# A change to a kernel

A Trainium2 kernel in raw Bass. Each change is traced through the code before it is run; then its result is given, and at the end why.

## The inputs

From the reference program:

~~~python
D_MODEL = 1024
BATCH = 1
SEQ = 256
DEPTH = 2
PLE_DIM = 256
R_HEADS = 4
R_DK = 64
R_DV = 128
R_CHUNK = 128
ROPE_BASE = 10000.0
M_HEADS = 4
M_DK = 64
M_DV = 128
M_CHUNK = 64
M_CONV = 4
AB_MIX = R_HEADS * R_DV + M_HEADS * M_DV
AB_SIZES = (R_HEADS * R_DK, R_HEADS * R_DK, R_HEADS * R_DV, R_HEADS * R_DV,
            M_HEADS * M_DK, M_HEADS * M_DK, M_HEADS * M_DV, M_HEADS * M_DV,
            M_HEADS, M_HEADS)
AB_COLS = sum(AB_SIZES)
N_HEADS = 16
N_KV_GROUPS = 2
HEAD_DIM = 64
CMP_BLOCK = 32
CMP_STRIDE = 16
CMP_HIDDEN = 256
SLC_BLOCK = 64
N_SELECT = 16
WINDOW = 512
Q_BLOCK = 128
NSA_SIZES = (N_HEADS * HEAD_DIM,) + (N_KV_GROUPS * HEAD_DIM,) * 6 + (N_HEADS * 3,)
NSA_COLS = sum(NSA_SIZES)
D_FF = 2816
FFN_CONV = 3
NEG = -1e30
BIG = 1e30
EPS = 1e-6
GRID_W = 64
CTX_LEN = 256
N_EVEN = (DEPTH + 1) // 2
N_ODD = DEPTH // 2
FOURIER_GROUPS = 4
FOURIER_GROUP_DIM = 128
FOURIER_WIDTH = FOURIER_GROUPS * FOURIER_GROUP_DIM
CONV_GROUPS = 4
CONV_WIDTH = 512
def setup_inputs(seed=0):
    out = dict(first_inputs(seed))
    for name, value in second_inputs(seed + 1).items():
        if name != "x":
            out[name + "_2"] = value
    return out
def setup_inputs(seed=0):
    import zlib
    import numpy as np
    out = dict(_drawn_inputs(seed))
    spreads = {}
    factors = {'ab_conv_b': 4.736,
     'ab_ret_norm_g': 5.344,
     'ab_ig_b': 8.0,
     'ab_m_norm_g': 5.768,
     'nsa_norm_g': 7.436,
     'nsa_q_norm_g': 8.0,
     'nsa_k_norm_g': 8.0,
     'nsa_cmp_pos_k': 8.0,
     'nsa_gate_b': 6.603,
     'ffn_norm_g': 2.882,
     'ffn_conv_b': 4.158,
     'ple_norm_g': 4.304,
     'ple_gate_norm_g': 8.0,
     'ctx_2': 13.323,
     'b_mod_2': 5.339,
     'norm_mix_g_2': 7.407,
     'norm_ffn_g_2': 36.559,
     'q_norm_g_2': 64.0,
     'k_norm_g_2': 64.0,
     'sink_logit_2': 8.0,
     'b_router_g_2': 57.612,
     'b_router_e_2': 64.0,
     'nsa_cmp_pos_v': 5.985,
     'c_ctx_2': 2.701}
    for name, (base, spread) in spreads.items():
        noise = np.random.default_rng([zlib.crc32(name.encode()), seed]).standard_normal(out[name].shape)
        drawn = base * np.exp(spread * noise) if base else spread * noise
        out[name] = __import__('jax').numpy.asarray(drawn.astype(out[name].dtype))
    for name, factor in factors.items():
        out[name] = (out[name] * factor).astype(out[name].dtype)
    return out
~~~

## The kernel

This version passes the check below. Parts that the changes do not touch are left out, as marked.

~~~python
from contextlib import ExitStack
import numpy as np
import concourse.bass as bass
from concourse import mybir
F32 = mybir.dt.float32
I32 = mybir.dt.int32
U32 = mybir.dt.uint32
ALU = mybir.AluOpType
ACT = mybir.ActivationFunctionType
AXX = mybir.AxisListType.X
P = 128
D = 1024
T = 256
KC = D // P
# ... lines 15 to 18 left out
NC_CMP = (T - 32) // 16 + 1
# ... lines 20 to 25 stand in the diff
def constant_table():
    entries = []
    def add(name, a):
        a = np.asarray(a, np.float64)
        full = np.zeros((P, a.shape[1]))
        full[:a.shape[0]] = a
        entries.append((name, full))
# ... lines 33 to 71 left out
    add("cmp_own", (r[:, None] // NC_CMP == np.arange(8)[None, :]))
    add("cmp_sum", (i[:, None] % 32 == np.arange(30)[None, :]) | (i[:, None] % 32 == 30))
# ... lines 74 to 84 stand in the diff
        return len(late) + (0 if name[:4] in ("deca", "head") else 1 if name.startswith("dft") else 2)
    entries.sort(key=lambda e: place(e[0]))
    at, o = {}, 0
    for name, full in entries:
        at[name] = (o, full.shape[1])
        o += full.shape[1]
    return np.concatenate([full for _, full in entries], 1).astype(np.float32), at
CONST, CONST_AT = constant_table()
# ... lines 93 to 101 left out
    at, cols, o = {}, [], 0
# ... lines 103 to 119 left out
    every = lambda v: np.broadcast_to(v.reshape(1, -1), (P, v.size))
# ... lines 121 to 124 left out
        full = np.zeros((P, v.shape[1]), np.float32)
        full[:v.shape[0]] = v
        at[name] = (o, v.shape[1])
# ... lines 128 to 132 left out
        self.name, self.sem, self.eng, self.table, self.n = name, sem, eng, table, 0
    def step(self, instr, *keys):
        instr.then_inc(self.sem, 1)
        self.n += 1
        for k in keys:
            assert (self.name, k) not in self.table or self.table[self.name, k] == self.n, k
            self.table[self.name, k] = self.n
        return instr
    def settle(self):
        self.eng.wait_ge(self.sem, self.n)
def build_program(nc, a, out, table, PARAM_AT, stop=None):
    ctx = ExitStack()
    with ctx:
        def sb(name, cols, dt=F32):
            return ctx.enter_context(nc.sbuf_tensor(name, [P, cols], dt))
        def sem(name):
            return ctx.enter_context(nc.semaphore(name))
        X = sb("resid", 4 * D)[:, :].rearrange("p (t d) -> p t d", t=4)
        HTF = sb("normed_t", KC * 512)[:, :]
        HT = HTF.rearrange("p (k t) -> p k t", k=KC)
        XS = sb("scaled", 2 * D)[:, :].rearrange("p (t d) -> p t d", t=2)
        ring = sb("ring", RING * 4096)
        CST = sb("consts", CONST_AT["decay0"][0] + 7760)
        Z = sb("arena", 12288)
        GB = sb("rows_bcast", 2 * D)[:, :].rearrange("p (t d) -> p t d", t=2)
# ... lines 158 to 161 left out
        PS = ctx.enter_context(nc.psum_tensor("psum", [P, 8, 512], F32))
        slots = [ring[:, i * 4096:(i + 1) * 4096] for i in range(RING)]
        sems = {n: sem(f"{n}_done") for n in ("pe", "act", "dve", "pool")}
# ... lines 165 to 170 left out
        def cst(name, rows=P):
            o, n = CONST_AT[name]
            return CST[0:rows, o:o + n]
        ident = cst("ident")
        def upto(who, key):
            return table.get((who, key), 1)
        def wait(eng, who, key):
            eng.wait_ge(sems[who], upto(who, key))
# ... lines 179 to 189 left out
        on = lambda st: stop is None or order.index(st) <= order.index(stop)
# ... lines 191 to 274 left out
        counts, last = [0] * RING, [None] * RING
# ... lines 276 to 283 left out
        def W(name):
# ... lines 285 to 291 stand in the diff
        modc_loaded = [sem(f"mod_columns{i}_loaded") for i in range(2)]
        gates_written = [sem(f"gate_rows{i}_written") for i in range(2)]
        gate_loaded = [sem(f"gate{j}_loaded") for j in range(4)]
        block = ctx.enter_context(nc.Block())
        def freed(eng, tile):
            wait(eng, "dve" if tile.startswith("mod") else "pe", tile + ".used")
# ... lines 298 to 374 left out
        def norm_dve(dv, p, name, tiles, g, shift=None, scaled=()):
# ... lines 376 to 380 left out
        def norm_columns(dv, p, name, tiles, g, shift=None):
# ... lines 382 to 413 left out
        def rows(te, name, t, bank, reader, n=512, c0=0, src=None, tag=None, last=False, kc=KC, k0=0, within=(-1, None)):
# ... lines 415 to 481 left out
            def gate_rows():
                pe.wait_ge(consts_loaded, 16)
                pe.wait_ge(sems["act"], upto("act", "ab.parts"))
                for j in range(2):
                    m = pe.matmul(PS[0:4, 2, 256 * j:256 * j + 256], cst("gate_sum")[:, 4 * j:4 * j + 4], GPART, start=True, stop=True)
                p.step(m, "ab.fsel")
# ... lines 488 to 689 left out
                def add(out, x, which, *key):
                    cut = (lambda w: w.rearrange("p (h e) -> p h e", h=2)) if len(out.shape) == 3 else lambda w: w
                    p.step(dv.tensor_tensor(out, cut(x), cut(ab_product(nm, which)), ALU.add), *key)
# ... lines 693 to 753 left out
            p.step(dv.tensor_tensor_scan(LN, cst("ones", 4), lf, 0.0, ALU.mult, ALU.add))
# ... lines 755 to 1240 left out
        NST = Z[:, 11862:12102]
# ... lines 1242 to 1713 left out
        EY = Z[:, 8192:12288].rearrange("p (c t) -> p c t", c=8)
# ... lines 1715 to 2276 left out
        XSF = XS.rearrange("p t d -> p (t d)")
        HS, HP = XSF[:, 1024:1536], XSF[:, 1536:2048]
        DEAD = CST[:, CONST_AT["decay0"][0]:][:, 0:7760]
        ROUTER = PRM[:, 0:288].rearrange("p (k n) -> p k n", k=8)
        TOKEN_IN = DEAD[:, 7680:7744].rearrange("p (c t) -> p c t", c=PAIRS)
        SLOT_GATE = DEAD[:, 7744:7760]
# ... lines 2283 to 2289 left out
        class Experts:
            def __init__(self, layer, nt, following):
                self.l, self.nt, self.following = layer, nt, following
# ... lines 2293 to 2299 stand in the diff
                self.router_in = s("router_loaded")
                self.xm_written = s("inputs_written")
                self.over_row_made = s("over_row_made")
# ... lines 2303 to 2309 stand in the diff
                self.t1, self.m1, self.t2, self.m2 = s("over_rows_turned"), s("over_hidden_ready"), s("over_hidden_turned"), s("over_block_ready")
# ... lines 2311 to 2320 left out
                rest = DEAD[:, 2944:3584]
# ... lines 2322 to 2335 stand in the diff
                self.w_loaded = [s(f"weights{i}_loaded") for i in range(self.ns)]
# ... lines 2337 to 2343 stand in the diff
                self.OXM = own[4].rearrange("p (t n) -> p t n", t=4)
                self.OS = Z[:, 0:CAP * nt].rearrange("p (t r) -> p t r", t=nt)
                self.ohit = Z[:, 256:256 + 2 * CAP * nt].rearrange("p (t k r) -> p t k r", t=nt, k=2)
# ... lines 2347 to 2362 stand in the diff
                self.G2 = q(5, 4 * nt).rearrange("p (t g) -> p t g", t=nt)
# ... lines 2364 to 2370 stand in the diff
                for part in self.slots[self.tile(c, q, h) % self.ns]:
# ... lines 2372 to 2374 left out
            EARLY = (0, 512, 2048, 4096)
# ... lines 2376 to 2381 left out
            def load_early(self, sp, n, part):
                i, q = n % self.ns, (n - self.ns) // self.lanes
                sp.wait_ge(sems["pe"], upto("pe", f"{self.L}.hid{2 * q + 1}.0" + (f".{part}" if part < 2 else "")))
                cols = slice(self.EARLY[part], self.EARLY[part + 1])
# ... lines 2386 to 2437 left out
            def sp(self, sp, tiles):
# ... lines 2439 to 2447 left out
                for i, (name, parts) in enumerate(tiles[:4]):
                    sp.wait_ge(sems["pe"], upto("pe", self.done_with(self.last_in(self.homes.index(f"own{i}")))))
# ... lines 2450 to 2458 stand in the diff
# ... lines 2459 to 2466 left out
            def pe_turn(self, te, c):
                pe, p, L, b = te.eng, te.p, self.L, c % 2
                pe.wait_ge(self.rows_in[b], 16 * (c // 2) + 16 * b)
# ... lines 2470 to 2479 stand in the diff
# ... lines 2480 to 2489 left out
            def pe_hidden(self, te, c, q, between=None):
                pe, p, L = te.eng, te.p, self.L
                self.loaded(pe, c, q)
                if q == 0:
# ... lines 2494 to 2499 stand in the diff
                    for h in range(self.lanes):
# ... lines 2501 to 2509 left out
            def pe_out(self, te, c):
# ... lines 2511 to 2516 left out
                for j in range(4):
# ... lines 2518 to 2531 stand in the diff
                            m = pe.matmul(PS[r, 6 + n, :], self.HGT[:, j, r], self.weights(c, 2, h, D * j + 512 * n, 512),
# ... lines 2533 to 2535 left out
                if ending:
                    product(0, (0, 1, 2, 3))
                    self.pe_combine(te, c, (0, 1))
                    pe.wait_ge(self.last_parts[0], 16 * self.lanes)
# ... lines 2540 to 2552 left out
            def pe_combine(self, te, c, part):
                pe, p, L = te.eng, te.p, self.L
# ... lines 2555 to 2569 stand in the diff
# ... lines 2570 to 2575 left out
            def pe(self, te):
# ... lines 2577 to 2622 left out
# ... lines 2623 to 2632 stand in the diff
                for b in range(4):
                    wait(pe, *te.banks[b])
                self.pe_first(te)
                te.banks = {}
                def lists():
                    pe.wait_ge(sems["dve"], upto("dve", f"{L}.hot"))
# ... lines 2639 to 2645 left out
                for c in range(self.groups):
# ... lines 2647 to 2652 stand in the diff
                    self.pe_hidden(te, c, 1)
                    late = self.nt == 2 and c == 0
                    if c + 1 < self.groups and not late:
# ... lines 2656 to 2676 stand in the diff
# ... lines 2677 to 2712 left out
# ... lines 2713 to 2721 stand in the diff
            def act(self, ac, p, after):
# ... lines 2723 to 2743 left out
                for c in range(self.groups):
# ... lines 2745 to 2748 left out
                    late = self.nt == 2 and c == 0
# ... lines 2750 to 2752 left out
# ... lines 2753 to 2759 stand in the diff
# ... lines 2760 to 2785 left out
            def dve_xt(self, dv, p, c):
# ... lines 2787 to 2793 stand in the diff
# ... lines 2794 to 2797 left out
                if nt == 4:
# ... lines 2799 to 2805 stand in the diff
                iota = cst("iota")[:, 0:NE]
# ... lines 2807 to 2833 left out
                per_choice = lambda table_: table_.to_broadcast([P, nt, 2, NE])
# ... lines 2835 to 2842 stand in the diff
                                            numbers.rearrange("p t n -> p (t n)").unsqueeze(2).unsqueeze(3).to_broadcast(every),
                                            number_in_slot.unsqueeze(1).to_broadcast(every), ALU.is_equal)
                p.step(dv.tensor_tensor(self.OHT, self.OH, cst("token")[:, 0:nt].unsqueeze(2).unsqueeze(3).to_broadcast([P, nt, 2, NE]), ALU.mult))
                dv.wait_ge(sems["pe"], upto("pe", f"{L}.rank"))
                rank = PS[:, 4, 0:32 * nt].rearrange("p (t e) -> p t e", t=nt)
                do(dv.tensor_tensor(self.FIRST, rank[:, :, 0:self.lanes], self.CT[:, 0:nt, 0:self.lanes], ALU.mult))
                p.step(in_slots(self.SEL, self.FIRST), f"{L}.sel")
# ... lines 2850 to 2861 stand in the diff
# ... lines 2862 to 2866 left out
                do(dv.tensor_tensor(self.GW[:, :, 1:2], self.tmp.unsqueeze(2), self.g0.unsqueeze(2), ALU.mult))
# ... lines 2868 to 2913 stand in the diff
                    late = self.nt == 2 and c == 0
                    if c + 1 < self.groups and not late:
                        self.dve_xt(dv, p, c + 1)
                    if c == 0:
# ... lines 2918 to 2952 stand in the diff
                        dv.wait_ge(self.selected, 6 * j + 5)
                        for d in range(2):
                            dv.tensor_tensor(OSG[:, 0:nt, d, :], otg[:, :, 0, :], otg[:, :, 1, :], ALU.add).then_inc(self.selected, 1)
# ... lines 2956 to 2959 left out
                        for i, (t, h) in enumerate(self.units):
                            dv.wait_ge(self.made, 2 * nt * j + i + 1)
                            cols = slice(512 * h, 512 * h + 512)
                            dv.tensor_tensor(self.OUT, PS[:, (5, 0)[i % 2], :], GB[:, t // 2, cols], ALU.mult).then_inc(self.added, 1)
                            dv.wait_ge(self.added, 4 * nt * j + 2 * i + 1)
                            dv.tensor_tensor(X[:, t, cols], X[:, t, cols], self.OUT, ALU.add).then_inc(self.added, 1)
# ... lines 2966 to 2971 left out
# ... lines 2972 to 2981 stand in the diff
                L = self.L
                for t in range(self.nt):
                    po.wait_ge(sems["act"], upto("act", f"{L}.xm{t}0"))
                    po.wait_ge(sems["act"], upto("act", f"{L}.xm{t}1"))
                    po.dma_start(xm_dram[P * t:P * t + P, :], XM[:, t, :]).then_inc(self.xm_written, 16)
                po.wait_ge(sems["dve"], upto("dve", f"{L}.list"))
                po.wait_ge(self.xm_written, 16 * self.nt)
# ... lines 2989 to 2993 left out
        def gate_rows(po, j, layer, v):
            for r in range(2 - layer):
                po.dma_start(GB[:, r, :], mod_dram[layer, r:r + 1, D * v:D * v + D].to_broadcast([P, D])).then_inc(gate_loaded[j], 16)
        @block.sync
        def _(sp):
# ... lines 2999 to 3013 left out
            for n in range(2):
                for t in range(2):
                    sp.wait_ge(sems["dve"], upto("dve", (f"moe1.x{t}" if n else "moe1.left") if on("out") else "end"))
                    cols = slice(512 * n, 512 * n + 512)
# ... lines 3018 to 3020 left out
        def _(po):
            p = Progress("pool", sems["pool"], po, table)
            po.wait_ge(sems["pe"], upto("pe", "ab.v.used"))
            for i in range(2):
                po.dma_start(GB[:, i, :], a["ple_norm_g"][i:i + 1, :].to_broadcast([P, D])).then_inc(emb_sem[i], 16)
            if on("mod"):
                mod_columns_pool(po, 0)
                mod_columns_pool(po, 1)
                for i in range(2):
                    po.wait_ge(gates_written[i], 16 * 4)
                po.wait_ge(sems["pe"], upto("pe", "em.b.used"))
# ... lines 3032 to 3038 stand in the diff
                gate_rows(po, 2, 1, 2)
            if on("out"):
                po.wait_ge(sems["dve"], upto("dve", "at.res11"))
# ... lines 3042 to 3146 left out
~~~

## The check

Each version is built for the chip and then run in the instruction-level simulator with its race detector on. The run must end, and the outputs must be finite and agree with the reference within bounds. A version can fail by a data race, a semaphore race, a deadlock, NaN or inf, wrong values, a read of memory that it has not written, or a refusal by the build. The simulator fills memory that was never written with NaN and refuses most reads of bytes that still belong to an earlier tile. The race detector takes semaphore waits and drains, with what follows from them, as order. Queue order serves between TensorE's matmuls and transposes, except in the row-tile case below; on another engine it does not order a compute instruction's write after an earlier compute instruction's read, whatever the distance. It also counts as data races, when nothing orders them, two engines on one PSUM bank and 32-partition quadrant, reads included; two matmuls from different row tiles of one tiling mode into one bank and quadrant; and two Pool instructions in which different Q7 cores both read or both write the same 16 partitions, the cores being counted from each operand's start partition. A wait on an engine's compute instruction covers its earlier compute instructions. Most reads of SBUF or PSUM bytes last written under another tensor's name are refused, padding included.

## Change 1, to the kernel above

~~~diff
--- before.py
+++ after.py
@@ -20,6 +20,7 @@
 NE = 32
 FE = 512
 CAP = 64
+ROOM = 32
 RING = 5
 PAIRS = NE // 2
 NO_TOKEN = 16384
@@ -74,11 +75,12 @@
     add("gate_sum", i[:, None] % 32 == np.arange(8)[None, :])
     add("up_to", (i[:, None] <= i[None, :]))
     add("iota", np.broadcast_to(np.arange(P), (P, P)))
-    rank = np.arange(CAP)
-    slot = (rank % 16) * 4 + 2 * ((rank >> 5 ^ rank >> 3) & 1) + ((rank >> 4 ^ rank >> 2) & 1)
-    add("number_in_slot", np.broadcast_to(np.argsort(slot) + 1, (P, CAP)))
+    number = np.full((2, 2, ROOM), -1.0)
+    number[0, 0] = number[1, 1] = (8 * np.arange(4)[None, :] + np.arange(8)[:, None] + 1).reshape(ROOM)
+    add("number_in_slot", np.broadcast_to(number.reshape(1, 2 * CAP), (P, 2 * CAP)))
+    add("slot_base", NO_TOKEN - 2 * P * (i[:, None] // ROOM % 2) - P * np.arange(2)[None, :])
     add("token", i[:, None] + P * np.arange(4)[None, :] - NO_TOKEN)
-    late = ("ident", "eps", "ones", "up_to", "iota", "number_in_slot", "token", "axcos0", "axsin0", "band0", "axcos1", "axsin1", "band1")
+    late = ("ident", "eps", "ones", "up_to", "iota", "number_in_slot", "slot_base", "token", "axcos0", "axsin0", "band0", "axcos1", "axsin1", "band1")
     def place(name):
         if name in late:
             return late.index(name)
@@ -285,7 +287,7 @@
             return slots[slot_of[name]]
         mod_dram = nc.dram_tensor("mod_rows", (2, 2, 6 * D), F32, kind="Internal").ap()
         xm_dram = nc.dram_tensor("expert_inputs", (4 * P, D), F32, kind="Internal").ap()
-        OVF, EIDX = sb("overflow_blocks", 20, I32), sb("expert_index", 32, U32)
+        OVF, EIDX = sb("overflow_blocks", 36, I32), sb("expert_index", 32, U32)
         GWK = sb("choice_gates", 8)
         LIST = sb("token_of_slot", PAIRS, I32)
         rows_written = [sem(f"mod_rows{i}_written") for i in range(2)]
@@ -2293,7 +2295,8 @@
                 self.lanes = 2 if nt == 4 else 4
                 self.cap, self.groups = P // self.lanes, NE // self.lanes
                 self.tiles = 3 * NE
-                self.over_row = cst("iota") if nt == 4 else DEAD[:, 3456:3456 + CAP]
+                self.blocks = 8 * nt
+                self.over_row = DEAD[:, 1024:1024 + CAP] if nt == 4 else DEAD[:, 3456:3456 + CAP]
                 L = f"moe{layer}"
                 self.L = L
                 s = lambda n: sem(f"{L}_{n}")
@@ -2303,7 +2306,6 @@
                 self.last_parts = [s(f"last_part{i}_loaded") for i in range(1 if nt == 4 else 2)]
                 self.rows_in = [s(f"rows_in{b}") for b in range(2)]
                 self.units = [(t, n) for g in range(nt // 2) for n in range(2) for t in (2 * g, 2 * g + 1)]
-                self.free = "yx" if nt == 2 else "yc"
                 self.unit_bank = [(5, 0, 1)[i % 3] for i in range(2 * nt)]
                 self.selected = s("over_selection_steps")
                 self.picked, self.xa = s("over_rows_picked"), s("over_rows_copied")
@@ -2322,14 +2324,14 @@
                 if nt == 4:
                     self.homes = ["free", "own0", "own1", "own2", "own4", "own3", "top", "mid", "normed"]
                     self.slots = [DEAD[:, 3584:7680], own[0], own[1], own[2], own[4], own[3], top, mid, HTF]
-                    self.YW = [DEAD[:, 0:1024], DEAD[:, 1024:2048]]
-                    self.turned, self.hidden_t, self.pick_at = DEAD[:, 2048:3072], XSF[:, 0:512], DEAD[:, 3072:3584]
+                    self.YW = DEAD[:, 0:1024]
+                    self.turned, self.hidden_t, self.pick_at = DEAD[:, 2048:3072], XSF[:, 0:512], DEAD[:, 3072:3328]
                 else:
                     at_tables = CST[:, CONST_AT["axcos0"][0]:][:, 0:4096]
                     self.homes = ["free", "own0", "own1", "own2", "mid", "top", "tables", "own3", "parts", "own4", "normed"]
                     parts = [X[:, 2:4, :].rearrange("p t d -> p (t d)"), GB[:, 1, :], Z[:, 2048:3072]]
                     self.slots = [DEAD[:, 3584:7680], own[0], own[1], own[2], mid, top, at_tables, own[3], parts, own[4], HTF]
-                    self.YW = [XSF[:, 0:1024], XSF[:, 272:400]]
+                    self.YW = XSF[:, 0:1024]
                     self.turned, self.hidden_t, self.pick_at = Z[:, 3072:4096], rest[:, 0:512], PRM[:, 290:546]
                 self.ns = len(self.slots)
                 self.slots = [v if h == "parts" else [v] for h, v in zip(self.homes, self.slots)]
@@ -2337,7 +2339,7 @@
                 four = lambda v: v.rearrange("p (j r) -> p j r", j=4)
                 self.XT = [[four(v[:, 0:512]), four(v[:, 512:1024])] for v in (self.turned, Z[:, 3072:4096])]
                 self.HGT = four(self.hidden_t)
-                self.PICK = self.pick_at.rearrange("p (t n) -> p t n", t=nt)
+                self.PICK = self.pick_at.rearrange("p (t n) -> p t n", t=2)
                 over = self.turned if nt == 4 else own[0]
                 self.OTG, self.OSL, self.OUT = self.hidden_t, over[:, 0:512], over[:, 512:1024]
                 self.o_slots = [mid, top, HTF]
@@ -2347,16 +2349,19 @@
                 R = XSF[:, 0:1024]
                 self.LG = R[:, 0:36 * nt].rearrange("p (t n) -> p t n", t=nt)
                 self.OH = R[:, 144:144 + 64 * nt].rearrange("p (t k e) -> p t k e", t=nt, k=2)
-                self.CT = R[:, 400:400 + 32 * (nt + 1)].rearrange("p (t e) -> p t e", t=nt + 1)
-                self.CNT, self.EX, self.END, self.STA = [R[:, 656 + 32 * i:688 + 32 * i] for i in range(4)]
-                self.OHW = self.YW[1][:, 0:64 * nt].rearrange("p (t k e) -> p t k e", t=nt, k=2)
-                self.FIRST = R[:, 560:560 + self.lanes * nt].rearrange("p (t h) -> p t h", t=nt)
+                self.halves = nt // 2
+                self.CT = R[:, 400:400 + 32 * (nt + self.halves)].rearrange("p (t e) -> p t e", e=NE)
+                self.FIRST = R[:, 592:592 + self.lanes * nt].rearrange("p (t h) -> p t h", t=nt)
+                by_half = lambda o: R[:, o:o + NE * self.halves].rearrange("p (h e) -> p h e", e=NE)
+                self.CNT, self.EXH, self.STA = by_half(608), by_half(672), by_half(800)
+                self.EX, self.END = R[:, 736:768], R[:, 768:800]
+                self.OHW = (DEAD[:, 3328:3584] if nt == 4 else XSF[:, 272:400]).rearrange("p (t k e) -> p t k e", t=nt, k=2)
                 self.SEL = XSF[:, 1280:1280 + P * nt].rearrange("p (t h r) -> p t h r", t=nt, h=self.lanes)
                 self.TM = SM[:, 256:256 + 64 * nt].rearrange("p (t k e) -> p t k e", t=nt, k=2)
-                self.M8 = R[:, 784:784 + 8 * nt].rearrange("p (t n) -> p t n", t=nt)
-                self.IF = R[:, 816:816 + 8 * nt].rearrange("p (t n) -> p t n", t=nt)
+                self.M8 = R[:, 864:864 + 8 * nt].rearrange("p (t n) -> p t n", t=nt)
+                self.IF = R[:, 896:896 + 8 * nt].rearrange("p (t n) -> p t n", t=nt)
                 self.OHT = XSF[:, 1024:1024 + 64 * nt].rearrange("p (t k e) -> p t k e", t=nt, k=2)
-                self.HR = (self.YW[0] if nt == 4 else rest)[:, 0:2 * self.cap * nt].rearrange("p (t k r) -> p t k r", t=nt, k=2)
+                self.HR = (self.YW if nt == 4 else rest)[:, 0:2 * self.cap * nt].rearrange("p (t k r) -> p t k r", t=nt, k=2)
                 q = lambda i, n: SM[:, 512 + 16 * i:512 + 16 * i + n]
                 self.gm, self.gv, self.g0, self.tmp = [q(i, nt) for i in range(4)]
                 self.GO = q(4, 4 * nt).rearrange("p (t g) -> p t g", t=nt)
@@ -2364,7 +2369,7 @@
                 self.GW = q(6, 2 * nt).rearrange("p (t k) -> p t k", t=nt)
                 self.rk, self.qq, self.st, self.sl_, self.ov = [q(i, 2 * nt).rearrange("p (t k) -> p t k", t=nt) for i in range(7, 12)]
                 self.EC = SM[0:1, 256:768].rearrange("p (j e) -> p j e", j=16)
-                self.EO = R[0:1, 848:868]
+                self.EO = R[0:1, 928:964]
             def tile(self, c, q, h):
                 return self.lanes * (3 * c + q) + h
             def weights(self, c, q, h, o, n):
@@ -2450,9 +2455,13 @@
                     load_tile(sp, name, parts)
                 sp.wait_ge(sems["dve"], upto("dve", self.L + ".over"))
                 sp.wait_ge(sems["pe"], upto("pe", f"{self.L}.out1.{self.groups - 1}"))
-                n = sp.value_load(OVF[0:1, 16:17], min_val=0, max_val=15)
+                n = sp.value_load(OVF[0:1, self.blocks:self.blocks + 1], min_val=0, max_val=self.blocks - 1)
                 with sp.If(n > 0):
                     sp.dma_start(self.OXM[:, 0:self.nt, :], xm_dram[0:P * self.nt, :].rearrange("(t p) d -> p t d", p=P)).then_inc(self.o_rows, 16)
+                    if self.nt == 4:
+                        sp.wait_ge(sems["dve"], upto("dve", f"{self.L}.yx1.{self.groups - 1}"))
+                        for r in range(2):
+                            sp.dma_start(GB[:, r, :], mod_dram[0, r:r + 1, 5 * D:6 * D].to_broadcast([P, D])).then_inc(self.o_rows, 16)
                     with sp.Fori(0, n) as j:
                         sp.wait_ge(self.y, j + 1)
                         e = sp.value_load(OVF[0:1, bass.ds(j, 1)], min_val=0, max_val=NE - 1)
@@ -2470,10 +2479,10 @@
                 if c >= 1:
                     pe.wait_ge(sems["act"], upto("act", f"{L}.xt0.{c - 1}"))
                     pe.wait_ge(sems["dve"], upto("dve", f"{L}.xt1.{c - 1}"))
-                if c >= 3:
-                    pe.wait_ge(sems["dve"], upto("dve", f"{L}.add{2 * self.nt - 1}.{c - 3}"))
-                if c >= 2 and self.nt == 2:
-                    pe.wait_ge(sems["dve"], upto("dve", f"{L}.add1.{c - 2}"))
+                if c >= 3 and self.nt == 2:
+                    pe.wait_ge(sems["dve"], upto("dve", f"{L}.add3.{c - 3}"))
+                if c >= 2:
+                    pe.wait_ge(sems["dve"], upto("dve", f"{L}.add1.{c - 2}" if self.nt == 2 else f"{L}.add03.{c - 2}"))
                 for hf in range(2):
                     for j in range(4):
                         m = pe.transpose(PS[:, hf, P * j:P * j + P], XG[:, b, 512 * hf + P * j:512 * hf + P * j + P], ident)
@@ -2494,6 +2503,8 @@
                     pe.wait_ge(sems["act"], upto("act", f"{L}.xt0.{c}"))
                 if c >= 1:
                     wait(pe, *(("act", f"{L}.silu.{c - 1}") if q == 0 else ("dve", f"{L}.prod.{c - 1}")))
+                if c >= 2 and q == 0 and self.nt == 4:
+                    pe.wait_ge(sems["dve"], upto("dve", f"{L}.add13.{c - 2}"))
                 for k in range(KC):
                     if (q, k) == (0, 4):
                         pe.wait_ge(sems["dve"], upto("dve", f"{L}.xt1.{c}"))
@@ -2518,14 +2529,17 @@
                     m = pe.transpose(PS[:, 4, P * j:P * j + P], HP[:, j::4], ident)
                 p.step(m, f"{L}.hidt.{c}")
                 if c >= 1 and not ending:
-                    self.pe_combine(te, c - 1, (2 * self.nt - 2, 2 * self.nt - 1))
+                    if self.nt == 4:
+                        self.pe_spread(te, c - 1, 1)
+                    else:
+                        self.pe_combine(te, c - 1, (2, 3))
                 if ending:
                     pe.matmul(PS[:, 6, 0:384], ident, CST[:, 0:384], start=True, stop=True)
                 self.loaded(pe, c, 2)
                 pe.wait_ge(sems["act"], upto("act", f"{L}.hgt.{c}"))
                 def product(n, rows_):
                     if c >= 1 and 0 in rows_:
-                        pe.wait_ge(sems["dve"], upto("dve", f"{L}.{self.free}{n}.{c - 1}"))
+                        pe.wait_ge(sems["dve"], upto("dve", f"{L}.yx{n}.{c - 1}"))
                     for j in rows_:
                         for h in range(self.lanes):
                             r = slice(self.cap * h, self.cap * h + self.cap)
@@ -2555,15 +2569,33 @@
                 pe.wait_ge(sems["dve"], upto("dve", f"{L}.pick.{c}"))
                 for i in part:
                     t, n = self.units[i]
-                    pe.wait_ge(sems["dve"], upto("dve", f"{L}.{('yx', 'yc')[t // 2]}{n}.{c}"))
+                    pe.wait_ge(sems["dve"], upto("dve", f"{L}.yx{n}.{c}"))
                     if i >= 3:
                         pe.wait_ge(sems["dve"], upto("dve", f"{L}.add{i - 3}.{c}"))
-                    elif i == 1 and self.nt == 2:
+                    elif i == 1:
                         pe.wait_ge(sems["act"], upto("act", f"{L}.xt0.{min(c + 1, self.groups - 1)}"))
                     elif i and c + 2 < self.groups:
-                        wait(pe, *(("act", f"{L}.xt0.{c + 2}") if i == 1 else ("dve", f"{L}.xt1.{c + 2}")))
-                    m = pe.matmul(PS[:, self.unit_bank[i], :], self.PICK[:, t, :], self.YW[t // 2][:, 512 * n:512 * n + 512], start=True, stop=True)
+                        pe.wait_ge(sems["dve"], upto("dve", f"{L}.xt1.{c + 2}"))
+                    m = pe.matmul(PS[:, self.unit_bank[i], :], self.PICK[:, t, :], self.YW[:, 512 * n:512 * n + 512], start=True, stop=True)
                     p.step(m, f"{L}.sum{i}.{c}")
+            def spread_bank(self, c, n, t):
+                if c == self.groups - 1:
+                    return ((4, 6, 5, 0), (3, 7, 1, 2))[n][t]
+                return ((5, 0, 4, 1), (5, 3, 2, 0))[n][t]
+            def pe_spread(self, te, c, n):
+                pe, p, L = te.eng, te.p, self.L
+                pe.wait_ge(sems["dve"], upto("dve", f"{L}.yx{n}.{c}"))
+                if n == 1 and c < self.groups - 1:
+                    pe.wait_ge(sems["dve"], upto("dve", f"{L}.add00.{c}"))
+                    if c + 2 < self.groups:
+                        pe.wait_ge(sems["act"], upto("act", f"{L}.xt0.{c + 2}"))
+                for i, (q, t) in enumerate(((0, 0), (1, 2), (2, 1), (3, 3), (2, 0), (3, 2), (0, 1), (1, 3))):
+                    r = slice(ROOM * q, ROOM * q + ROOM)
+                    if i >= 4:
+                        pe.wait_ge(sems["pe"], upto("pe", f"{L}.half{n}{t}.{c}"))
+                    m = pe.matmul(PS[:, self.spread_bank(c, n, t), :], self.PICK[r, t % 2, :], self.YW[r, 512 * n:512 * n + 512],
+                                  start=i < 4, stop=i >= 4)
+                    p.step(m, f"{L}.{('half', 'sum')[i // 4]}{n}{t}.{c}")
             def pe_slot_gates(self, te):
                 pe, p, L = te.eng, te.p, self.L
                 pe.wait_ge(sems["dve"], upto("dve", f"{L}.ohw"))
@@ -2623,10 +2655,11 @@
                 nt, b = self.nt, 4
                 pe.wait_ge(sems["dve"], upto("dve", f"{L}.ct"))
                 te.take(b, "dve", f"{L}.rk")
-                ones, blocks = cst("ones")[:, 0:P], PS[:, b, 0:32 * (nt + 1)].rearrange("p (t e) -> p t e", e=NE)
+                ones, blocks = cst("ones")[:, 0:P], PS[:, b, 0:32 * (nt + self.halves)].rearrange("p (t e) -> p t e", e=NE)
                 pe.matmul(blocks, cst("up_to"), self.CT, start=True, stop=False)
+                behind = {0: slice(1, 5, 3), 1: slice(4, 5), 2: slice(3, 6, 2), 3: slice(5, 6)} if nt == 4 else {0: slice(1, 3), 1: slice(2, 3)}
                 for t in range(nt):
-                    m = pe.matmul(blocks[:, t + 1:nt + 1, :], ones, self.CT[:, t:t + 1, :].to_broadcast([P, nt - t, NE]),
+                    m = pe.matmul(blocks[:, behind[t], :], ones, self.CT[:, t:t + 1, :].to_broadcast([P, 2 - t % 2, NE]),
                                   start=False, stop=t == nt - 1)
                 p.step(m, f"{L}.rank")
                 te.idle_product(6 if self.nt == 2 else 5, 256)
@@ -2647,6 +2680,8 @@
                     self.pe_hidden(te, c, 0, lists if c == 0 else None)
                     if c >= 1 and self.nt == 2:
                         self.pe_combine(te, c - 1, range(2 if c < self.groups - 1 else 4))
+                    elif c >= 1:
+                        self.pe_spread(te, c - 1, 0)
                     if (c, self.nt) == (self.groups - 1, 2):
                         for _ in range(8):
                             pe.matmul(PS[:, 6, :], ident, CST[:, 0:512], start=True, stop=True)
@@ -2656,21 +2691,19 @@
                         self.pe_turn(te, c + 1)
                     if c == 0:
                         self.pe_slot_gates(te)
-                    elif self.nt == 4:
-                        self.pe_combine(te, c - 1, range(2 * self.nt - 2))
                     if c == 1:
                         pe.wait_ge(sems["dve"], upto("dve", L + ".over"))
-                        n = pe.value_load(OVF[0:1, 16:17], min_val=0, max_val=15)
+                        n = pe.value_load(OVF[0:1, self.blocks:self.blocks + 1], min_val=0, max_val=self.blocks - 1)
                     self.pe_out(te, c)
                     if late:
                         self.pe_turn(te, 1)
                 with pe.If(n > 0):
-                    pe.wait_ge(self.o_rows, 16)
+                    pe.wait_ge(self.o_rows, 48 if self.nt == 4 else 16)
                     if self.nt == 2:
                         pe.wait_ge(sems["dve"], upto("dve", f"{L}.add1.{self.groups - 1}"))
                     with pe.Fori(0, n) as j:
                         pe.wait_ge(self.y, j + 1)
-                        pe.wait_ge(sems["dve"], upto("dve", f"{L}.{self.free}0.{self.groups - 1}"))
+                        pe.wait_ge(sems["dve"], upto("dve", f"{L}.yx0.{self.groups - 1}"))
                         pe.wait_ge(self.selected, 6 * j + 3)
                         for t in range(self.nt):
                             for h in range(2):
@@ -2713,9 +2746,14 @@
                 with pe.Else():
                     pass
                 last = self.groups - 1
-                self.pe_combine(te, last, range(0 if self.nt == 4 else 2, 2 * self.nt))
+                if self.nt == 4:
+                    for n in range(2):
+                        self.pe_spread(te, last, n)
+                    te.banks = {self.spread_bank(last, n, t): ("dve", f"{L}.add{n}{t}.{last}") for t in range(4) for n in range(2)}
+                    return
+                self.pe_combine(te, last, (2, 3))
                 te.banks = {b: ("dve", f"{L}.add{i}.{last}") for i, b in enumerate(self.unit_bank)}
-                te.banks |= {6: ("dve", f"{L}.{self.free}0.{last}"), 7: ("dve", f"{L}.{self.free}1.{last}")}
+                te.banks |= {6: ("dve", f"{L}.yx0.{last}"), 7: ("dve", f"{L}.yx1.{last}")}
             def act_xt(self, ac, p, c):
                 ac.wait_ge(sems["pe"], upto("pe", f"{self.L}.turn0.{c}"))
                 p.step(ac.activation(self.XT[c % 2][0], PS[:, 0, :].rearrange("p (j r) -> p j r", j=4), ACT.Copy), f"{self.L}.xt0.{c}")
@@ -2753,7 +2791,7 @@
                     p.step(ac.activation(self.HGT, PS[:, 4, :].rearrange("p (j r) -> p j r", j=4), ACT.Copy), f"{L}.hgt.{c}")
                     if c == 1:
                         ac.wait_ge(sems["dve"], upto("dve", L + ".over"))
-                        n = ac.value_load(OVF[0:1, 16:17], min_val=0, max_val=15)
+                        n = ac.value_load(OVF[0:1, self.blocks:self.blocks + 1], min_val=0, max_val=self.blocks - 1)
                     if late:
                         self.act_xt(ac, p, 1)
                 ac.activation(SM[0:1, 831:832], cst("ones", 1)[:, 0:1], ACT.Copy).then_inc(self.y, 1)
@@ -2787,7 +2825,7 @@
                 dv.wait_ge(sems["pe"], upto("pe", f"{self.L}.turn1.{c}"))
                 p.step(dv.tensor_copy(self.XT[c % 2][1], PS[:, 1, :].rearrange("p (j r) -> p j r", j=4)), f"{self.L}.xt1.{c}")
             def dve(self, dv, p):
-                L, nt, l, cap, last = self.L, self.nt, self.l, self.cap, self.groups - 1
+                L, nt, l, room, last = self.L, self.nt, self.l, ROOM, self.groups - 1
                 def do(instr, *key):
                     p.step(instr, *key)
                     p.settle()
@@ -2799,7 +2837,7 @@
                     self.columns(dv, p, 2)
                 self.columns(dv, p, nt - 1)
                 dv.wait_ge(sems["pe"], upto("pe", f"n.{L}.tr{nt - 1}1"))
-                p.step(dv.memset(self.CT[:, nt, :], 0.0))
+                p.step(dv.memset(self.CT[:, nt:nt + self.halves, :], 0.0))
                 for t in range(nt):
                     logits(t)
                 p.settle()
@@ -2835,8 +2873,11 @@
                 def in_slots(hot, numbers):
                     n = numbers.shape[2]
                     if nt == 4:
-                        return dv.tensor_tensor(hot, numbers.unsqueeze(3).to_broadcast([P, nt, n, cap]),
-                                                cst("number_in_slot").unsqueeze(1).unsqueeze(1).to_broadcast([P, nt, n, cap]), ALU.is_equal)
+                        every = [P, 2, 2 * n, CAP]
+                        return dv.tensor_tensor(hot.rearrange("p (h j) n r -> p h (j n) r", h=2),
+                                                numbers.rearrange("p (h j) n -> p h (j n)", h=2).unsqueeze(3).to_broadcast(every),
+                                                cst("number_in_slot").rearrange("p (h r) -> p h r", h=2).unsqueeze(2).to_broadcast(every),
+                                                ALU.is_equal)
                     every = [P, nt * n, 8, 4]
                     number_in_slot = cst("iota")[:, 1:33].rearrange("p (b a) -> p a b", b=4)
                     return dv.tensor_tensor(hot.rearrange("p t n (a b) -> p (t n) a b", b=4),
@@ -2850,12 +2891,13 @@
                 do(dv.tensor_tensor(self.TM, self.OH, per_choice(rank.unsqueeze(2)), ALU.mult))
                 do(dv.tensor_reduce(self.rk, self.TM, AXX, ALU.add))
                 p.step(in_slots(self.HR, self.rk), f"{L}.hot")
-                p.step(dv.tensor_copy(self.CNT, PS[:, 4, 32 * nt:32 * nt + 32]), f"{L}.rk")
+                p.step(dv.tensor_copy(self.CNT, PS[:, 4, 32 * nt:32 * (nt + self.halves)].rearrange("p (h e) -> p h e", e=NE)), f"{L}.rk")
                 self.dve_xt(dv, p, 0)
                 dv.wait_ge(sems["pe"], upto("pe", f"{L}.lists"))
                 do(dv.tensor_scalar(LIST[:, 0:self.groups], PS[:, 5, 0:self.groups], float(NO_TOKEN), None, ALU.add), f"{L}.list")
-                for t in range(nt):
-                    p.step(dv.tensor_scalar(TOKEN_IN[:, 0:self.groups, t], PS[:, 5, 0:self.groups], float(NO_TOKEN - P * t), None, ALU.add))
+                for j in range(2):
+                    base = cst("slot_base")[:, j:j + 1] if nt == 4 else float(NO_TOKEN - P * j)
+                    p.step(dv.tensor_scalar(TOKEN_IN[:, 0:self.groups, j], PS[:, 5, 0:self.groups], base, None, ALU.add))
                 dv.wait_ge(sems["act"], upto("act", f"{L}.gexp"))
                 do(dv.tensor_reduce(self.gv, self.G2, AXX, ALU.add))
                 do(dv.reciprocal(self.gv, self.gv))
@@ -2868,46 +2910,62 @@
                 p.step(dv.tensor_tensor(self.OHW, self.OH, four(self.GW, NE), ALU.mult), f"{L}.ohw")
                 BIG = 1.5 * 2 ** 23
                 c_if = self.IF[:, :, 0:2]
-                p.step(dv.tensor_scalar(self.EX, self.CNT, -1.0 - (cap - 1) / 2, 1.0 / cap, ALU.add, ALU.mult))
-                do(dv.tensor_scalar(self.qq, self.rk, -(cap + 1) / 2, 1.0 / cap, ALU.add, ALU.mult))
-                p.step(dv.tensor_scalar(self.EX, self.EX, BIG, None, ALU.add))
+                p.step(dv.tensor_scalar(self.EXH, self.CNT, -1.0 - (room - 1) / 2, 1.0 / room, ALU.add, ALU.mult))
+                do(dv.tensor_scalar(self.qq, self.rk, -(room + 1) / 2, 1.0 / room, ALU.add, ALU.mult))
+                p.step(dv.tensor_scalar(self.EXH, self.EXH, BIG, None, ALU.add))
                 do(dv.tensor_scalar(self.qq, self.qq, BIG, None, ALU.add))
-                p.step(dv.tensor_scalar(self.EX, self.EX, -BIG, 0.0, ALU.add, ALU.max))
+                p.step(dv.tensor_scalar(self.EXH, self.EXH, -BIG, 0.0, ALU.add, ALU.max))
                 do(dv.tensor_scalar(self.qq, self.qq, -BIG, None, ALU.add))
+                if nt == 4:
+                    do(dv.tensor_tensor(self.EX, self.EXH[:, 0, :], self.EXH[:, 1, :], ALU.add))
+                else:
+                    do(dv.tensor_copy(self.EX, self.EXH[:, 0, :]))
                 do(dv.tensor_tensor_scan(self.END, cst("ones")[:, 0:32], self.EX, 0.0, ALU.mult, ALU.add))
-                do(dv.tensor_tensor(self.STA, self.END, self.EX, ALU.subtract))
-                p.step(dv.tensor_tensor(self.TM, self.OH, per_choice(self.STA.unsqueeze(1).unsqueeze(1)), ALU.mult))
-                p.step(dv.scalar_tensor_tensor(out=self.rk, in0=self.qq, scalar=-float(cap), in1=self.rk, op0=ALU.mult, op1=ALU.add))
+                do(dv.tensor_tensor(self.STA[:, 0, :], self.END, self.EX, ALU.subtract))
+                if nt == 4:
+                    do(dv.tensor_tensor(self.STA[:, 1, :], self.STA[:, 0, :], self.EXH[:, 0, :], ALU.add))
+                every = [P, self.halves, 4, NE]
+                p.step(dv.tensor_tensor(self.TM.rearrange("p (h j) k e -> p h (j k) e", j=2), self.OH.rearrange("p (h j) k e -> p h (j k) e", j=2),
+                                        self.STA.unsqueeze(2).to_broadcast(every), ALU.mult))
+                p.step(dv.scalar_tensor_tensor(out=self.rk, in0=self.qq, scalar=-float(room), in1=self.rk, op0=ALU.mult, op1=ALU.add))
                 p.step(dv.scalar_tensor_tensor(out=self.sl_, in0=self.qq, scalar=float(NE - 1), in1=c_if, op0=ALU.add, op1=ALU.subtract))
                 do(dv.tensor_scalar(self.ov, self.qq, 1.0, None, ALU.min))
                 do(dv.tensor_reduce(self.st, self.TM, AXX, ALU.add))
                 do(dv.tensor_tensor(self.st, self.st, self.sl_, ALU.add))
                 do(dv.tensor_tensor(self.st, self.st, self.ov, ALU.mult))
                 do(dv.tensor_tensor(self.st, self.st, c_if, ALU.add))
-                do(dv.scalar_tensor_tensor(out=self.rb, in0=self.st, scalar=float(cap), in1=self.rk, op0=ALU.mult, op1=ALU.add))
-                dv.tensor_scalar(self.rb, self.rb, -float(cap * NE + 1), None, ALU.add).then_inc(self.selected, 1)
-                do(dv.tensor_copy(self.EO[:, 16:17], self.END[0:1, 31:32]))
+                do(dv.scalar_tensor_tensor(out=self.rb, in0=self.st, scalar=float(room), in1=self.rk, op0=ALU.mult, op1=ALU.add))
+                dv.tensor_scalar(self.rb, self.rb, -float(room * NE + 1), None, ALU.add).then_inc(self.selected, 1)
+                blocks = self.blocks
+                p.step(dv.tensor_copy(self.EO[:, blocks:blocks + 1], self.END[0:1, 31:32]))
                 do(dv.tensor_copy(GWK[:, 0:2 * nt].rearrange("p (t k) -> p t k", t=nt), self.GW))
-                do(dv.tensor_tensor(self.EC, self.END[0:1].unsqueeze(1).to_broadcast([1, 16, 32]),
-                                    iota[0:1, 0:16].unsqueeze(2).to_broadcast([1, 16, 32]), ALU.is_le))
-                do(dv.tensor_reduce(self.EO[:, 0:16], self.EC, AXX, ALU.add))
-                do(dv.tensor_scalar(self.EO[:, 0:16], self.EO[:, 0:16], float(NE - 1), None, ALU.min))
-                do(dv.tensor_copy(OVF[0:1, 0:17], self.EO[:, 0:17]), L + ".over")
-                def weighted(c, n, kind):
-                    if kind == 0:
-                        dv.wait_ge(sems["pe"], upto("pe", f"{L}.out{n}.{c}"))
+                for first in range(0, blocks, 16):
+                    do(dv.tensor_tensor(self.EC, self.END[0:1].unsqueeze(1).to_broadcast([1, 16, 32]),
+                                        iota[0:1, first:first + 16].unsqueeze(2).to_broadcast([1, 16, 32]), ALU.is_le))
+                    do(dv.tensor_reduce(self.EO[:, first:first + 16], self.EC, AXX, ALU.add))
+                do(dv.tensor_scalar(self.EO[:, 0:blocks], self.EO[:, 0:blocks], float(NE - 1), None, ALU.min))
+                do(dv.tensor_copy(OVF[0:1, 0:blocks + 1], self.EO[:, 0:blocks + 1]), L + ".over")
+                def weighted(c, n):
+                    dv.wait_ge(sems["pe"], upto("pe", f"{L}.out{n}.{c}"))
                     cols = slice(512 * n, 512 * n + 512)
-                    p.step(dv.scalar_tensor_tensor(out=self.YW[kind][:, cols], in0=PS[:, 6 + n, :], scalar=SLOT_GATE[:, c:c + 1],
-                                                   in1=GB[:, kind, cols], op0=ALU.mult, op1=ALU.mult), f"{L}.{('yx', 'yc')[kind]}{n}.{c}")
+                    p.step(dv.scalar_tensor_tensor(out=self.YW[:, cols], in0=PS[:, 6 + n, :], scalar=SLOT_GATE[:, c:c + 1],
+                                                   in1=GB[:, 0, cols], op0=ALU.mult, op1=ALU.mult), f"{L}.yx{n}.{c}")
                 def add(c, i, *keys):
                     t, n = self.units[i]
                     dv.wait_ge(sems["pe"], upto("pe", f"{L}.sum{i}.{c}"))
                     xr = X[:, t, 512 * n:512 * n + 512]
                     p.step(dv.tensor_tensor(xr, xr, PS[:, self.unit_bank[i], :], ALU.add), f"{L}.add{i}.{c}", *keys)
+                def add_spread(c, n, t, *keys):
+                    dv.wait_ge(sems["pe"], upto("pe", f"{L}.sum{n}{t}.{c}"))
+                    xr = X[:, t, 512 * n:512 * n + 512]
+                    p.step(dv.tensor_tensor(xr, xr, PS[:, self.spread_bank(c, n, t), :], ALU.add), f"{L}.add{n}{t}.{c}", *keys)
                 for c in range(self.groups):
                     early = 0 if nt == 4 or c == 0 else 2 if c < last else 4
                     for i in range(early):
                         add(c - 1, i)
+                    if nt == 4 and c:
+                        for t in (0, 2, 1, 3):
+                            add_spread(c - 1, 0, t)
                     dv.wait_ge(sems["pe"], upto("pe", f"{L}.hid3.{c}"))
                     dv.wait_ge(sems["act"], upto("act", f"{L}.silu.{c}"))
                     p.step(dv.tensor_tensor(HP, HS, PS[:, 3, :], ALU.mult), f"{L}.prod.{c}")
@@ -2918,35 +2976,35 @@
                         dv.wait_ge(sems["pe"], upto("pe", f"{L}.gates"))
                         p.step(dv.tensor_copy(SLOT_GATE[:, 0:self.groups], PS[:, 5, 0:self.groups]))
                         p.settle()
-                        dv.wait_ge(gate_loaded[1 + 2 * l], 32 - 16 * l)
+                        dv.wait_ge(gate_loaded[1 + 2 * l], 64 - 48 * l)
+                    elif nt == 4:
+                        for t in (0, 2, 1, 3):
+                            add_spread(c - 1, 1, t)
                     else:
-                        for i in range(early, 2 * nt):
+                        for i in range(early, 4):
                             add(c - 1, i)
-                    p.step(dv.tensor_tensor(self.PICK[:, 0:nt, :], cst("iota").unsqueeze(1).to_broadcast([P, nt, P]),
-                                            TOKEN_IN[:, c, 0:nt].unsqueeze(2).to_broadcast([P, nt, P]), ALU.is_equal), f"{L}.pick.{c}")
+                    p.step(dv.tensor_tensor(self.PICK, cst("iota").unsqueeze(1).to_broadcast([P, 2, P]),
+                                            TOKEN_IN[:, c, 0:2].unsqueeze(2).to_broadcast([P, 2, P]), ALU.is_equal), f"{L}.pick.{c}")
                     if c == 1:
-                        n_over = dv.value_load(OVF[0:1, 16:17], min_val=0, max_val=15)
+                        n_over = dv.value_load(OVF[0:1, self.blocks:self.blocks + 1], min_val=0, max_val=self.blocks - 1)
                     for n in range(2):
-                        for kind in range(nt // 2):
-                            if (c, n, kind) != (last, 1, 1):
-                                weighted(c, n, kind)
+                        weighted(c, n)
                         if (c, n, nt) == (last, 0, 2):
                             add(c, 0)
                             add(c, 1)
                     if late:
                         self.dve_xt(dv, p, 1)
                 with dv.If(n_over > 0):
-                    if nt == 2:
-                        dv.tensor_scalar(self.over_row, cst("iota")[:, 0:CAP], float(cap), float(NO_TOKEN), ALU.is_ge, ALU.mult).then_inc(self.over_row_made, 1)
-                        dv.wait_ge(self.over_row_made, 1)
-                        dv.tensor_tensor(self.over_row, self.over_row, cst("iota")[:, 0:CAP], ALU.add).then_inc(self.over_row_made, 1)
-                        dv.wait_ge(self.over_row_made, 2)
+                    dv.tensor_scalar(self.over_row, cst("iota")[:, 0:CAP], float(room), float(NO_TOKEN), ALU.is_ge, ALU.mult).then_inc(self.over_row_made, 1)
+                    dv.wait_ge(self.over_row_made, 1)
+                    dv.tensor_tensor(self.over_row, self.over_row, cst("iota")[:, 0:CAP], ALU.add).then_inc(self.over_row_made, 1)
+                    dv.wait_ge(self.over_row_made, 2)
                     with dv.Fori(0, n_over) as j:
                         dv.wait_ge(self.selected, 6 * j + 1)
                         dv.tensor_tensor(self.ohit, four(self.rb, CAP), row_of(self.over_row, CAP), ALU.is_equal).then_inc(self.selected, 1)
                         dv.wait_ge(self.selected, 6 * j + 2)
                         dv.tensor_tensor(self.OS, self.ohit[:, :, 0, :], self.ohit[:, :, 1, :], ALU.add).then_inc(self.selected, 1)
-                        dv.tensor_scalar(self.rb, self.rb, -float(cap), None, ALU.add).then_inc(self.selected, 1)
+                        dv.tensor_scalar(self.rb, self.rb, -float(room), None, ALU.add).then_inc(self.selected, 1)
                         otg = self.OTG[:, 0:2 * CAP * nt].rearrange("p (t k r) -> p t k r", t=nt, k=2)
                         dv.tensor_tensor(otg, self.ohit, four(GWK[:, 0:2 * nt].rearrange("p (t k) -> p t k", t=nt), CAP), ALU.mult)\
                             .then_inc(self.selected, 1)
@@ -2972,10 +3030,11 @@
                 for i, (t, n) in enumerate(self.units):
                     if i == 7 and self.following:
                         norm_columns(dv, p, self.following, (0,), lambda t: MODC[:, 1, 0, 1, :], lambda t: MODC[:, 1, 0, 0, :])
-                    if nt == 4 or i >= 2:
-                        add(last, i, *([f"{L}.x{t}"] if n else []), *([L + ".end"] if i == 2 * nt - 1 else []))
-                    if i == 2 and nt == 4:
-                        weighted(last, 1, 1)
+                    keys = ([f"{L}.x{t}"] if n else []) + ([L + ".end"] if i == 2 * nt - 1 else [])
+                    if nt == 4:
+                        add_spread(last, n, t, *keys)
+                    elif i >= 2:
+                        add(last, i, *keys)
                     if i in (4, 5) and self.following:
                         norm_scale(dv, p, self.following, i - 4)
             def pool(self, po):
@@ -3032,7 +3091,8 @@
                 gate_rows(po, 0, 0, 2)
             if on("moe0"):
                 po.wait_ge(sems["dve"], upto("dve", "em.res03"))
-                gate_rows(po, 1, 0, 5)
+                for q in range(4):
+                    po.dma_start(GB[ROOM * q:ROOM * q + ROOM, 0, :], mod_dram[0, q % 2:q % 2 + 1, D * 5:D * 6].to_broadcast([ROOM, D])).then_inc(gate_loaded[1], 16)
                 moe[0].pool(po)
             if on("at"):
                 po.wait_ge(sems["dve"], upto("dve", "moe0.end"))
~~~

### Trace

1. Hunks in order.
   - Constants: `ROOM = 32`; `number_in_slot` grows from 64 to 128 columns; new `slot_base` (2 columns), listed in `late`.
   - `OVF` 20→36 columns. `blocks = 8 * nt`; `over_row` for nt=4 goes to DEAD 1024:1088; `self.free` is removed.
   - `YW` becomes one buffer. `PICK` has two tiles, and for nt=4 sits at DEAD 3072:3328.
   - OHW for nt=4 goes to DEAD 3328:3584.
   - sp: overflow count from `OVF[blocks]`; for nt=4 two GB loads on `o_rows`.
   - pe: `pe_turn` and `pe_hidden` waits, new `pe_spread` (K=32 row tiles), `behind` slices in rank, `o_rows` 48, `te.banks`.
   - dve: `in_slots`, TOKEN_IN, per-half overflow arithmetic, `weighted`, `add_spread`, `gate_loaded` 64.
   - pool: four 32-partition gate DMAs into GB row 0.

2. Constants. `number[0,0]` and `number[1,1]` each hold a permutation of 1..32, the rest −1. Flat index is h·64 + half·32 + s. A token of tiles 0,1 can match only slots 0..31 of its expert, one of tiles 2,3 only slots 32..63. Rank times one-hot is 0 or ≥1, so −1 never matches. `slot_base` is (128,1) minus (1,2), giving (128,2). Growth is 66 columns plus 16 words, 328 bytes; the total cannot be formed because other buffers are left out.

3. R layout at nt=4: LG 0:144, OH 144:400, CT 400:592 (6×32), FIRST 592:600, CNT 608:672, EXH 672:736, EX 736:768, END 768:800, STA 800:864, M8 864:896, IF 896:928, EO 928:964. No overlaps. At nt=2: OHW 272:400, CT 400:496, and the rest are shorter or the same. DEAD at nt=4: YW 0:1024, `over_row` 1024:1088, turned 2048:3072, PICK 3072:3328, OHW to 3584, and the free slot starts at 3584. It closes.

4. Rank matmuls at nt=4. `start=True` covers blocks 0..5. t=0 adds to `slice(1,5,3)` = blocks 1 and 4 with a broadcast of 2. t=1 adds to block 4 with 1. t=2 adds to blocks 3 and 5. t=3 adds to block 5. Ranks are therefore per half and CNT holds per-half totals. nt=2 gives blocks 1,2 and then 2, as before. Every written-bit touched was set by the first matmul, so all add.

5. Operand shapes of `in_slots`: hot [P,4,2,64] merged to [P,2,4,64] (strides 128 and 64 merge), numbers [P,2,4] broadcast, constants [P,2,1,64] broadcast. Three free dimensions are used. The TOKEN_IN scalar is a [P,1] fp32 pointer operand, which the Trainium skill's VectorE page allows.

6. Overflow arithmetic. CNT=32 gives 15.5/32→0 and CNT=33 gives 16.5/32→1. For qq=1: st = STA+32, so rb = 32·(STA+32)+(rk−32)−1025 = 32·STA+rk−33, i.e. 0 for rk=33 in block STA. Non-overflow: at most 32·31+32−1025 = −1. STA[1] = STA[0]+EXH[0] places the second half's blocks after the first's. Each half has 512 choices, so at most 15 extra blocks, 30 in all, under `max_val` 31. EC runs twice, with iota 0:16 and 16:32, and `iota` is 32 wide. Each write of EC follows a `do` settle. GW is saved to GWK before EC is written. `over_row` masks slots ≥32 with NO_TOKEN. It closes.

7. Gates. Partitions 32q take mod row q%2, and q odd is the second half, so one `weighted` suffices. Four DMAs × 16 = 64 = `64 - 48*0`; layer 1 waits for 16, one row. The overflow path still reads `GB[:, t // 2]`. sp reloads both rows after `yx1.last`, so the last `weighted` has read GB; total on `o_rows` is 16+32 = 48, the only value pe waits for. DVE reads GB after `made`, which pe issues after 48. sp's read of mod_dram follows pool's `gates_written` wait through `gate_loaded` and `yx1`. Does sp wait on something that needs sp? `yx1.last` stands before the DVE `If` and needs only `out1.last`, already waited. No cycle.

8. `pe_spread` semantics. q=0,2 are half 0 of lanes 0,1; q=1,3 are half 1. Pairs: t0 from q0,q2; t2 from q1,q3; t1 from q2,q0; t3 from q3,q1. Complete, and PICK index t%2 agrees with `slot_base`. Two row tiles write each bank. Can they collide? The second waits on `half{n}{t}`, the completion of the first. The first four go to four different banks.

9. Banks, middle trip c. `pe_spread(c-1,0)` uses 5,0,4,1.
   - Bank 5: `add10.{c-2}`, covered by the `add13.{c-2}` wait in `pe_hidden` (DVE adds go 0,2,1,3).
   - Bank 0: turn(c) read by `xt0.c`, waited at q=0; `spread(c-2,1)` t3 covered by add13.
   - Bank 4: `hgt.{c-1}` was waited in `pe_out`.
   - Bank 1: `xt1.c` was waited at k=4.

   Then turn(c+1) writes 0 and 1 after `add03.{c-1}`. The transposes into bank 4 need `prod.c`, which DVE issues after all `add0*.{c-1}`; the line with that wait is left out, though HP cannot be read without it.

10. `pe_spread(c-1,1)` uses 5,3,2,0. Bank 5 has the `add00` wait. Banks 3 and 2 were read by prod.c and silu.c, before HP was transposed. Bank 0 has `xt0.{c+1}` by `c + 2 < groups`. At trip 15 there is no turn(16), so is `add01.14` ordered before bank 0? `prod.15` follows it on DVE and feeds the transposes, so yes. The next `pe_hidden(c+1,0)` writes bank 2 after add13.{c-1}. First trip c=1: bank 5 held gates, copied out before yx0.0.

11. Last: n=0 on 4,6,5,0 and n=1 on 3,7,1,2, eight distinct banks. yx0.15 releases 6 and follows `add13.14`; yx1.15 releases 7. After overflow, banks 5 and 0 were also reused before; the loop's tail waits are left out.

12. WAR on PICK and YW: PICK(c) is written after sum13.{c-1}, the last sum issued. YW(c) waits on out{n}.c, issued after both spreads of c−1. The X add chain is ordered through sum ← yx on PE. SBUF closes.

13. Tail. DVE runs `norm_columns` for the following stage before `add13.15` (bank 2). If the following stage's tile-0 transposes take bank 2, that is a cycle; formerly bank 0 stood there. Their bank choice is left out, so the printed lines show no fault.

14. Weighing. The riskiest new access is two row tiles into one bank, closed by `pe.wait_ge(sems["pe"], upto("pe", f"{L}.half{n}{t}.{c}"))`. Bank 0 at trip 15 closes through prod.15. Remaining doubt is the hand-over of bank 2 and the overflow tail, both in left-out lines. The forecast is that it passes.

Verdict before the run: it passes the check (chance of passing: 77 in 100).

### Result

The version passed the check. It also gave the right result on a Trainium2 chip.

## Why change 1 passed

A near version failed with a data race:

~~~text
PsumBankConflict: PSUM bank conflict (core 0): PE WRITE(psum) and the earlier PE WRITE(psum) both use PSUM bank 5, partitions 0-31, and nothing orders them: the earlier instruction is PE instruction #2446 and engine PE is only synchronized with PE instructions through #2421. PSUM collision: two Tensor Engine matmuls from different row tiles (stationary operands at SBUF partitions 0 and 64, tiling mode 32x128) write the same PSUM bank quadrant (partitions 0-127 and 0-127) without ordering. The PE array runs different row tiles of one tiling mode concurrently; on trn2 this is NRT error 1004 (PSUM_COLLISION) at 4 or more fp32 columns per matmul and silently wrong sums at 1-2 columns.
[cut]
~~~

From that version to this one:

~~~diff
--- before.py
+++ after.py
@@ -2575,4 +2575,6 @@
                     elif i == 1:
                         pe.wait_ge(sems["act"], upto("act", f"{L}.xt0.{min(c + 1, self.groups - 1)}"))
+                    elif i and c + 2 < self.groups:
+                        pe.wait_ge(sems["dve"], upto("dve", f"{L}.xt1.{c + 2}"))
                     m = pe.matmul(PS[:, self.unit_bank[i], :], self.PICK[:, t, :], self.YW[:, 512 * n:512 * n + 512], start=True, stop=True)
                     p.step(m, f"{L}.sum{i}.{c}")
@@ -2590,8 +2592,9 @@
                 for i, (q, t) in enumerate(((0, 0), (1, 2), (2, 1), (3, 3), (2, 0), (3, 2), (0, 1), (1, 3))):
                     r = slice(ROOM * q, ROOM * q + ROOM)
+                    if i >= 4:
+                        pe.wait_ge(sems["pe"], upto("pe", f"{L}.half{n}{t}.{c}"))
                     m = pe.matmul(PS[:, self.spread_bank(c, n, t), :], self.PICK[r, t % 2, :], self.YW[r, 512 * n:512 * n + 512],
                                   start=i < 4, stop=i >= 4)
-                    if i >= 4:
-                        p.step(m, f"{L}.sum{n}{t}.{c}")
+                    p.step(m, f"{L}.{('half', 'sum')[i // 4]}{n}{t}.{c}")
             def pe_slot_gates(self, te):
                 pe, p, L = te.eng, te.p, self.L
~~~

`pe_spread` contracts over 32 partitions at a time. Each PSUM bank therefore gets two matmuls from different row tiles: t=0 from q=0 then q=2, t=2 from q=1 then q=3, t=1 from q=2 then q=0, t=3 from q=3 then q=1. The line that keeps this right is `pe.wait_ge(sems["pe"], upto("pe", f"{L}.half{n}{t}.{c}"))`, placed before each matmul with `i >= 4`. It can work because all eight matmuls now step the semaphore.

The near version lacked that wait and stepped only the `sum` matmuls. Its message names bank 5 and stationary operands at SBUF partitions 0 and 64, with PE synchronized only through #2421 against the earlier #2446. Partitions 0 and 64 are q=0 and q=2, so the likely pair is `(0, 0)` then `(2, 0)`. Both `spread_bank` rows used before the last group give t=0 bank 5, so the bank alone does not show which `n`.

The rule comes from the check's text, the message and the PSUM page of the Trainium skill: different row tiles of one tiling mode may not write one bank and quadrant unordered, and TensorE issue order does not serve there. The restored `xt1` wait guards bank 1 in `pe_combine` for nt=2, another matter.

The trace in hindsight. The forecast was right. Step 8 decided it: it found the two row tiles per bank, the pairing and the `half` wait, and saw that the first four matmuls use four banks. Recounts agree: 66 columns plus 16 words are 328 bytes; the rank slices reach blocks 1 and 4, 4, 3 and 5, 5; rb is 32·STA at rank 33, slot 0 of block STA; each half gives at most 15 extra blocks; `o_rows` reaches 48. Step 9 rested on the left-out wait before the HP transposes, step 11 on the left-out overflow tail, step 13 on the next stage's unprinted banks. The pass settles the feared bank 2 cycle of step 13: there is none. Whether the check's inputs enter the overflow branch is not shown.

To carry over. When a matmul is split into row tiles (here K=32 slices at partitions 0, 32, 64, 96) that accumulate into one PSUM bank, check for a wait that covers the earlier tile's matmul, or an explicit drain, before the later one, and where the wait is on TensorE's own semaphore, as with `half` here, that the earlier one or a TensorE matmul after it increments that semaphore.
